# A change to a kernel

A Trainium2 kernel in raw Bass. Each change is traced through the code before it is run; then its result is given, and at the end why.

## The inputs

From the reference program:

~~~python
D_MODEL = 1024
BATCH = 1
SEQ = 1024
DEPTH = 1
CTX_LEN = 256
GRID_W = 64
MIX_WIDTH = D_MODEL
HY_WIDTH = MIX_WIDTH // 2
HG_WIDTH = MIX_WIDTH - HY_WIDTH
HG_HEADS = 4
HG_HEAD_DIM = HG_WIDTH // HG_HEADS
HY_ORDER = 2
HY_SHORT = 3
HY_BANDS = 16
HY_POS_DIM = 2 * HY_BANDS + 1
HY_FILTER_HIDDEN = 64
HY_DECAY_TARGET = 1e-2
HY_FAST_DECAY = 0.3
HY_SLOW_DECAY = 1.5
HY_WINDOW_SHIFT = 0.05
CHUNK = 64
N_EXPERTS = 16
CAPACITY_FACTOR = 2
EXPERT_FF = 2 * D_MODEL
IN_COLS = 3 * HY_WIDTH + 5 * HG_WIDTH
EPS = 1e-6
DEPTH_2 = 2
MIX_W = D_MODEL
FOURIER_W = MIX_W // 4
FOURIER_GROUPS = 4
FOURIER_GD = FOURIER_W // FOURIER_GROUPS
POOL_W = MIX_W // 4
POOL_WINDOWS = (2, 4, 8, 16)
POOL_GD = POOL_W // len(POOL_WINDOWS)
ATTN_W = MIX_W - FOURIER_W - POOL_W
QK_DIM = 64
V_DIM = 2 * QK_DIM
N_HEADS = ATTN_W // V_DIM
QK_W = N_HEADS * 2 * QK_DIM
Q_BLOCK = 128
ROPE_THETA = 10000.0
A_OFF = 0
B_OFF = A_OFF + FOURIER_W
Q_OFF = B_OFF + POOL_W
K_OFF = Q_OFF + QK_W
def setup_inputs(seed=0):
    out = dict(first_inputs(seed))
    for name, value in second_inputs(seed + 1).items():
        if name != "x":
            out[name + "_2"] = value
    return out
def setup_inputs(seed=0):
    import zlib
    import numpy as np
    out = dict(_drawn_inputs(seed))
    spreads = {}
    factors = {'ctx': 8.0,
     'c_ctx': 8.0,
     'hy_conv_b': 5.138,
     'hy_pos_b1': 3.801,
     'hy_freq1': 8.0,
     'hy_pos_b2': 3.218,
     'hy_freq2': 8.0,
     'hy_norm_g': 5.101,
     'hg_lb': 5.534,
     'hg_norm_g': 7.145,
     'norm2_g': 4.88,
     'ctx_2': 2.706,
     'norm_g_2': 4.217,
     'qk_norm_g_2': 8.0,
     'lam_vecs_2': 8.0,
     'subln_g_2': 7.177}
    for name, (base, spread) in spreads.items():
        noise = np.random.default_rng([zlib.crc32(name.encode()), seed]).standard_normal(out[name].shape)
        drawn = base * np.exp(spread * noise) if base else spread * noise
        out[name] = jnp.asarray(drawn.astype(out[name].dtype))
    for name, factor in factors.items():
        out[name] = (out[name] * factor).astype(out[name].dtype)
    return out
~~~

## The kernel

This version passes the check below. Parts that the changes do not touch are left out, as marked.

~~~python
import math
from contextlib import ExitStack, contextmanager
import concourse.bass as bass
import numpy as np
from concourse import mybir
F32 = mybir.dt.float32
F32R = mybir.dt.float32r
BF16 = mybir.dt.bfloat16
U32 = mybir.dt.uint32
ALU = mybir.AluOpType
ACT = mybir.ActivationFunctionType
AX = mybir.AxisListType.X
P = 128
D = 1024
KD = D // P
SEQ = 1024
NT = SEQ // P
CTX = 256
NC_ = CTX // P
TOK = SEQ + CTX
BANK = 512
GRID = 64
EPS = 1e-6
HY = 512
# ... lines 25 to 41 left out
        self.sem, self.n = sem, 0
# ... lines 43 to 48 left out
        self.sem, self.base = sem, 0
    def at(self, k):
        return self.base + 16 * k
    def close(self, k):
        self.base += 16 * k
class Core:
    def __init__(self, nc, io, tap):
        self.nc, self.io, self.tap = nc, io, tap
# ... lines 57 to 61 left out
        self.load = [Lane(self.sem(f"load_done_{i}")) for i in range(12)]
# ... lines 63 to 76 left out
        self.core, self.nc, self.name = core, core.nc, name
# ... lines 78 to 82 left out
    def sb(self, name, shape, dt=F32):
        return self.stack.enter_context(self.nc.sbuf_tensor(f"{self.name}_{name}", shape, dt))
# ... lines 85 to 88 left out
        core = self.core
# ... lines 90 to 93 left out
    def dma_sem(self, name):
        return self.core.sem(f"{self.name}_{name}")
    @contextmanager
    def block(self):
        core = self.core
        mine, core.used_sems = core.used_sems, []
# ... lines 100 to 114 left out
        self.high, self.low = st.sb(name + "_high", shape, F32R), st.sb(name + "_low", shape, F32R)
# ... lines 116 to 122 left out
    at, n = {}, 0
    for name, k in vec:
        at[name] = n
# ... lines 126 to 133 left out
def stage_mods(core, ahead_w, ahead_x):
    nc, io = core.nc, core.io
# ... lines 136 to 138 left out
    with Stage(core, "mods") as st:
# ... lines 140 to 143 left out
        raw = [st.sb(f"raw{i}", [P, KD, BANK]) for i in range(RING)]
# ... lines 145 to 152 left out
        high, low = st.sem("high"), st.sem("low")
        halves = [slice(0, KD // 2), slice(KD // 2, KD)]
# ... lines 155 to 161 left out
        with st.block() as block:
# ... lines 163 to 204 left out
            def _(act):
# ... lines 206 to 210 left out
                for i in range(len(groups)):
# ... lines 212 to 214 left out
                    for c in halves:
                        nc.scalar.activation(w[i % RP].high[:, c, :], raw[i][:, c, :], ACT.Copy).then_inc(high, 1)
# ... lines 217 to 267 left out
class Vectors:
# ... lines 269 to 271 left out
        self.core, self.nc = core, core.nc
        self.jobs = [("col", g) for g in self.COLS] + [("row", g) for g in self.ROWS] + [("late", i) for i in range(LATE_EARLY)]
        self.N, self.NC, self.NR = len(self.jobs), len(self.COLS), len(self.ROWS)
        self.raw = [st.sb(f"vec{i}", [P, KD // 2, BANK]) for i in range(self.SLOTS)]
# ... lines 276 to 290 left out
        j, half = divmod(h, 2)
# ... lines 292 to 299 left out
    def load_biases(self, sp):
        for to, g in self.bias_of:
            sp.dma_start(to, self.core.io["ada_b"][0][g * BANK:(g + 2) * BANK].partition_broadcast(2)).then_inc(self.biases, 16)
    def add(self, dve, q):
        j, c = divmod(q, self.STEPS)
        kind, _ = self.jobs[j]
# ... lines 306 to 327 left out
        kind, _ = self.jobs[j]
# ... lines 329 to 349 left out
        core, c0 = self.core, 4 * self.COLS[0]
# ... lines 351 to 367 left out
    def copy(self, act, j):
# ... lines 369 to 371 left out
        self.nc.scalar.activation(self.rows[r % 2], self.row_bank[r % 2][0:2, :], ACT.Copy).then_inc(self.copied, 1)
    def store(self, sp, j):
        r = j - self.NC
        kind, g = self.jobs[j]
        if kind == "row":
            sp.wait_ge(self.biased, r + 1)
            to = self.core.mod_rows[0][:, g * BANK:(g + 1) * BANK]
        else:
            sp.wait_ge(self.copied, r - self.NR + 1)
            to = late_rows(self.core, g)
        sp.dma_start(to, self.rows[r % 2]).then_inc(self.kept[r % 2].sem, 16)
# ... lines 383 to 385 left out
    def close(self):
        for r in range(2):
            self.kept[r].close((self.N - self.NC) // 2)
class NextRows:
    STEPS, SLOTS, FINISH = 4, 4, 5
    def __init__(self, core, st, x, whole, spent, staged, banks):
        self.core, self.nc = core, core.nc
        self.N = len(LATE) - LATE_MID
        self.raw = [t.rearrange("p (k n) -> p k n", n=BANK) for t in x]
# ... lines 395 to 397 left out
        self.high, self.low = ([t[:, 4 * v:4 * v + 4, :].rearrange("p h t -> p (h t)") for v in range(2)] for t in staged)
# ... lines 399 to 408 left out
    def split_high(self, act, j):
# ... lines 410 to 412 left out
        for v in range(2):
            self.nc.scalar.activation(self.high[v], self.acc[j % 2][v], ACT.Copy).then_inc(self.highs, 1)
# ... lines 415 to 445 left out
    def finish(self, pe, j):
# ... lines 447 to 450 left out
        to = self.bank[j % 2][0:2, :]
# ... lines 452 to 457 left out
    def copy(self, act, j):
# ... lines 459 to 463 left out
        self.nc.scalar.activation(self.rows[j % 2], self.bank[j % 2][0:2, :], ACT.Copy).then_inc(self.copied, 1)
# ... lines 465 to 473 left out
        self.core, self.nc = core, core.nc
# ... lines 475 to 479 left out
        io = self.core.io
# ... lines 481 to 503 left out
        for part in (TWO_PI_HI, TWO_PI_LO):
# ... lines 505 to 512 left out
class LateMods:
    RING, ROWS, N = 2, 2, LATE_MID
    def __init__(self, core, st, rows):
        self.core, self.nc = core, core.nc
        self.raw = [st.sb(f"raw{i}", [P, KD, BANK]) for i in range(self.RING)]
# ... lines 518 to 535 left out
    def copy(self, act, j):
# ... lines 537 to 539 left out
        self.nc.scalar.activation(self.rows[j % self.ROWS][:, :], self.bank[j % 2][0:2, :], ACT.Copy).then_inc(self.copied, 1)
# ... lines 541 to 547 left out
    def close(self):
        for r in range(self.RING):
            self.lane[r].close(len(range(r, self.N - LATE_EARLY, self.RING)))
        for r in range(self.ROWS):
            self.kept[r].close(len(range(r, self.N - LATE_EARLY, self.ROWS)))
def stage_front(core, name, segs, order, groups, rope=None, space=None, late=None, given=None, follow=False, mod=None,
                ahead=None, filter_inputs=None, vectors=False):
    nc, io = core.nc, core.io
# ... lines 556 to 564 left out
    for i, (g, _) in enumerate(jobs):
# ... lines 566 to 579 left out
    RX, RS, NB, KP = 4, 6, 4, 4
    with Stage(core, name) as st:
# ... lines 582 to 600 left out
        whole = [whole0 if ahead and i == 0 else st.sb(f"whole{i}", [P, KD, P]) for i in range(2)]
# ... lines 602 to 604 left out
        (rms_done, xn_done, turned, out_a, out_v, split, done, copied_a, copied_v, high, low, w_free) = (
            st.sem(k) for k in ("rms", "xn", "turned", "out_a", "out_v", "split", "product", "copied_a", "copied_v",
                                "high", "low", "w_free"))
# ... lines 608 to 657 left out
        with st.block() as block:
# ... lines 659 to 739 left out
            def _(pool):
                def low_of(t):
                    for half, moved in enumerate((out_a, out_v)):
                        pool.wait_ge(moved, t + 1)
                        c = slice(4 * half, 4 * half + 4)
                        hi, lo = (v[:, c, tiles[t][3]] for v in (hT.high, hT.low))
                        nc.gpsimd.tensor_tensor(lo, whole[t % 2][:, c, :], hi.bitcast(F32), ALU.subtract).then_inc(split, 1)
# ... lines 747 to 762 left out
                def part(b):
# ... lines 764 to 806 left out
            def _(act):
# ... lines 808 to 814 left out
                def measure(t):
                    if rescaled_tile(t):
                        act.wait_ge(rescaled, t - FIRST + 1)
                        src, to = x2[t % 2], x[t % RX][:, :]
                    else:
                        x_loaded(act, t)
                        src, to = x[t % RX][:, :], passed
# ... lines 822 to 824 left out
                def modulate(t):
# ... lines 826 to 833 left out
                    nc.scalar.activation(hT.high[:, 0:4, at], whole[t % 2][:, 0:4, :], ACT.Copy).then_inc(out_a, 1)
                def split_high(g, k):
# ... lines 836 to 841 left out
                    nc.scalar.activation(w.high[:, k, :], raw[:, k, :], ACT.Copy).then_inc(high, 1)
                def evacuate(i):
# ... lines 844 to 847 left out
                    nc.scalar.activation(out[o % RS][:, 0:m], bank[i % NB][:, 0:m], ACT.Copy).then_inc(copied_a, 1)
# ... lines 849 to 859 left out
                def place(c):
                    if c >= 2:
                        act.wait_ge(core.hstore[RS + c % 2].sem, core.hstore[RS + c % 2].at(stores_of(c % 2, c)))
                    for v in range(units[c + 1] - units[c]):
# ... lines 864 to 866 left out
                        if v < 2:
                            nc.scalar.activation(staged[c % 2][0][:, 4 * v:4 * v + 4, :], src, ACT.Copy).then_inc(rplaced, 1)
                        else:
                            nc.scalar.activation(staged[c % 2][1][0:QK, 0:HM:2, :], src[0:QK, :, :], ACT.Copy)
                            nc.scalar.activation(staged[c % 2][1][QK:P, 1:HM:2, :], src[QK:P, :, :], ACT.Copy).then_inc(rplaced, 1)
                def key_high(b):
# ... lines 873 to 875 left out
                    nc.scalar.activation(stacked[b % 2].bitcast(F32R), y[b % 2].unsqueeze(2).to_broadcast([P, HM, 2, QK]),
                                         ACT.Copy).then_inc(keyed, 1)
# ... lines 878 to 1140 left out
        self.raw = [rest[:, i * SEQ:(i + 1) * SEQ] for i in range(HY_RAW)]
# ... lines 1142 to 1151 left out
    raw, lane = hyena_raw(core, i)
# ... lines 1153 to 1155 left out
    nc, raw = core.nc, hyena_raw(core, i)[0]
# ... lines 1157 to 1161 left out
def hyena_fold(core, n, tile, natural):
    half = SEQ // 2
    add, sub = core.hyena_start.fold[n % 2]
    lo, hi = tile[:, 1:half], tile[:, SEQ - 1:half:-1] if natural else tile[:, half + 1:SEQ]
# ... lines 1166 to 1169 left out
def stage_filter(core, name="filter"):
    nc, io = core.nc, core.io
    HF = NT // 2
    RS = 6
    with Stage(core, name) as st:
# ... lines 1175 to 1179 left out
        w_high, w_low = (st.sb(k, [P, 2, 2, HY], F32R) for k in ("w_high", "w_low"))
        lag0 = st.sb("lag0", [P, 2])
        fold = [[st.sb(f"sum{o}", [P, NT, HY]), st.sb(f"dif{o}", [P, NT, HY])] for o in range(2)]
        whole, first = [st.sb(f"abs{i}", [P, 2, HY]) for i in range(2)], [st.sb(f"first{i}", [P, HY]) for i in range(2)]
# ... lines 1184 to 1193 left out
        core.hyena_start = start = HyenaStart(core)
# ... lines 1195 to 1197 left out
        with st.block() as block:
# ... lines 1199 to 1266 left out
            def _(act):
                act.wait_ge(core.load[8].sem, core.load[8].at(2))
                nc.scalar.activation(wave_high[HFF:P, :], wave[HFF:P, :], ACT.Copy).then_inc(high, 1)
                nc.scalar.activation(hs[0:HFF, :], wave[0:HFF, :], ACT.Copy).then_inc(high, 1)
                for o in range(2):
                    act.wait_ge(wfold, o + 1)
                    nc.scalar.activation(w_high[:, o, :, :], w_fold[:, o, :, :], ACT.Copy).then_inc(whigh, 1)
# ... lines 1274 to 1281 left out
            def _(pool):
                core.pool(pool, nc.gpsimd.memset(ones[:, :], 1.0))
                nc.gpsimd.memset(w_low[HFF:P, :, :, :].bitcast(F32), 0.0).then_inc(ones_set, 1)
# ... lines 1285 to 1298 left out
            def _(dve):
# ... lines 1300 to 1319 left out
                def size(o, j):
# ... lines 1321 to 1323 left out
                    to = a if j else acc[o][:, :]
# ... lines 1325 to 1337 left out
                def scale(i):
# ... lines 1339 to 1341 left out
                    for odd in range(2):
                        dve.wait_ge(spec, 2 * i + odd + 1)
                        to = eo[odd][i % 2][:, :]
# ... lines 1345 to 1392 left out
        at = [0]
# ... lines 1394 to 1413 left out
def stage_hyena(core, name="hyena"):
    nc, io = core.nc, core.io
# ... lines 1416 to 1419 left out
    with Stage(core, name) as st:
# ... lines 1421 to 1425 left out
        at = [0]
# ... lines 1427 to 1451 left out
        ring, turning = [(2, 4, 6), (2, 4, 0)], (0, 6)
# ... lines 1453 to 1470 left out
        with st.block() as block:
# ... lines 1472 to 1491 left out
            def _(pool):
                core.stored(pool, core.hstore[0:6])
                nc.gpsimd.memset(ones[:, :], 1.0).then_inc(ones_set, 1)
                for o in range(2):
# ... lines 1496 to 1503 left out
                    for f in range(FT):
                        F, Q = o * FT + f, o * (FT - 1) + f
# ... lines 1506 to 1531 left out
            def _(act):
                def head_gates(act):
# ... lines 1534 to 1539 left out
                    nc.scalar.activation(head.q, head.q, ACT.Copy, scale=float(P) ** -0.5).then_inc(hg_q, 1)
# ... lines 1541 to 1559 left out
                def place_u(m):
                    c = m % CH
                    for s in range(2):
                        act.wait_ge(turned, 2 * m + s + 1)
                        nc.scalar.activation(u[s][:, :, c * P:(c + 1) * P],
                                             bank[turning[m // CH] + s][:, :].rearrange("p (j c) -> p j c", c=P),
                                             ACT.Copy).then_inc(u_ready, 1)
# ... lines 1567 to 1573 left out
                def copy_half(n):
# ... lines 1575 to 1578 left out
                    nc.scalar.activation(copied[n % 2], odd[:, :], ACT.Copy).then_inc(half_copied, 1)
# ... lines 1580 to 1598 left out
                def copy_result(n):
# ... lines 1600 to 1604 left out
                    nc.scalar.activation(copied[n % 2], result(n)[1][:, :], ACT.Copy).then_inc(b_copied, 1)
# ... lines 1606 to 1770 left out
            def _(dve):
# ... lines 1772 to 1785 left out
                def part(n):
# ... lines 1787 to 1840 left out
                def finish(n):
# ... lines 1842 to 1844 left out
                    to = x if o else mix[c]
# ... lines 1846 to 1938 left out
def stage_hgrn(core, name="hgrn"):
    nc, io = core.nc, core.io
    H, TL = HG_HEADS, NT + NC_
    ORDER = [[NT + c for c in range(NC_)] + list(range(NT)), [NT + c for c in reversed(range(NC_))] + list(reversed(range(NT)))]
# ... lines 1943 to 1949 left out
    with Stage(core, name) as st:
        v = st.sb("v", [P, TL, BANK])
        mask = st.sb("mask", [P, 4 * NB, P])
        S = [[st.sb(f"s{d}{i}", [P, NT, P]) for d in range(2)] for i in range(2)]
# ... lines 1954 to 1977 left out
        core.out_first = dead[:, 0:BANK].rearrange("p (h c) -> p h c", c=P), dead[:, BANK:2 * BANK]
# ... lines 1979 to 1982 left out
        def halves(tile, side, l, u):
# ... lines 1984 to 1999 left out
        with st.block() as block:
# ... lines 2001 to 2035 left out
            def _(act):
# ... lines 2037 to 2045 left out
                def queries(h):
                    act.wait_ge(core.load[2 + h % 2].sem, core.load[2 + h % 2].at((h + 1) // 2))
                    core.act(act, nc.scalar.activation(q_[h % 2][:, :, :], q_[h % 2][:, :, :], ACT.Silu))
                    nc.scalar.activation(q_[h % 2][:, :, :], q_[h % 2][:, :, :], ACT.Copy, scale=float(P) ** -0.5).then_inc(qscaled, 1)
# ... lines 2050 to 2080 left out
                def kt_copy(h, k):
# ... lines 2082 to 2086 left out
                    nc.scalar.activation(kt[n % 2][:, 0:m, :], bank[turn_bank(n)][:, 0:m * P].rearrange("p (s k) -> p s k", k=P),
                                         ACT.Copy).then_inc(kts, 1)
                def o_copy(h, t):
# ... lines 2090 to 2093 left out
                    nc.scalar.activation(ob[n % 4][:, :], bank[3 + 2 * (n % 2)][:, 0:P], ACT.Copy).then_inc(ocopied, 1)
# ... lines 2095 to 2222 left out
            def _(dve):
# ... lines 2224 to 2261 left out
                def exponents(u, j):
# ... lines 2263 to 2265 left out
                    if side == 0:
                        nc.vector.tensor_tensor(pieces(j, u), middles(side, l, u), halves(KX, side, l, u), ALU.add).then_inc(dd, 1)
                    else:
                        nc.vector.tensor_tensor(pieces(j, u), halves(X, side, l, u), middles(side, l, u), ALU.subtract).then_inc(dd, 1)
# ... lines 2270 to 2274 left out
                def carry_state(h, k):
                    n = h * NSB + k
                    dve.wait_ge(ds, n + 1)
                    for j, s in enumerate(batch(k)):
                        d, i = divmod(s, STEPS)
                        new = bank[6 + n % 2][:, j * P:(j + 1) * P]
                        to = s0[:, :] if i == 0 else S[h % 2][d][:, ORDER[d][i + 1], :]
# ... lines 2282 to 2384 left out
def stage_mix_norm(core, raw, yo, hT, logits, name="mixout"):
    nc, io = core.nc, core.io
    H = HG_HEADS
    WP = 4
    RY, RX = 3, 4
    with Stage(core, name) as st:
# ... lines 2391 to 2400 left out
        w_raw = [raw[0][:, i * 2 * D:(i + 1) * 2 * D].rearrange("p (k n) -> p k n", n=BANK) for i in range(2)]
# ... lines 2402 to 2407 left out
        hyena, gain, rooted, silu, gated, turned, placed, done, added, w_high, w_low, y_high, y_low = (
# ... lines 2409 to 2412 left out
        with st.block() as block:
            @block.sync
            def _(sp):
# ... lines 2416 to 2427 left out
                def load_w(p):
                    half, part = divmod(p, 2)
                    if p >= 2:
                        sp.wait_ge(w_low, p - 1)
                    sp.dma_start(w_raw[p % 2], io["w_out"][0][part * BANK:(part + 1) * BANK, half * BANK:(half + 1) * BANK].rearrange(
# ... lines 2433 to 2453 left out
            def w_piece(p):
                half, part = divmod(p, 2)
                k, c = slice(4 * part, 4 * part + 4), slice(half * BANK, (half + 1) * BANK)
                return w_raw[p % 2], w.high[:, k, c], w.low[:, k, c]
            @block.scalar
            def _(act):
# ... lines 2460 to 2471 left out
                def place(t):
                    act.wait_ge(turned, t + 1)
                    nc.scalar.activation(yT[:, 4:8, t * P:(t + 1) * P],
                                         bank[0][:, :].rearrange("p (k t) -> p k t", t=P), ACT.Copy,
# ... lines 2476 to 2478 left out
                    if t >= RY:
                        act.wait_ge(done, 2 * (t - RY + 1))
                    nc.scalar.activation(y[t % RY].high[:, :, :], yT[:, :, t * P:(t + 1) * P], ACT.Copy).then_inc(y_high, 1)
# ... lines 2482 to 2493 left out
                for p in range(WP):
                    act.wait_ge(core.load[8 + p % 2].sem, core.load[8 + p % 2].at(p // 2 + 1))
                    raw_, hi, _ = w_piece(p)
                    nc.scalar.activation(hi, raw_, ACT.Copy).then_inc(w_high, 1)
# ... lines 2498 to 2511 left out
            def _(pe):
# ... lines 2513 to 2540 left out
                for t in range(NT):
                    if 1 <= t < NT - 1:
                        turn(t + 1)
                    pe.wait_ge(y_low, t + 1)
                    for half in range(2):
# ... lines 2546 to 2548 left out
                        for k in range(KD):
                            if n < 2 and k % 4 == 0:
                                pe.wait_ge(w_low, 2 * n + k // 4 + 1)
                            part = k // 4
                            last = product(nc, bank[1 + 2 * (n % 2) + part][:, :], y[t % RY][:, k, :],
# ... lines 2554 to 2566 left out
            def _(dve):
# ... lines 2568 to 2578 left out
                def results(t):
# ... lines 2580 to 2582 left out
                    for half in range(2):
                        n = 2 * t + half
                        c = slice(half * BANK, (half + 1) * BANK)
# ... lines 2586 to 2605 left out
                for p in range(WP):
                    dve.wait_ge(w_high, p + 1)
                    raw_, hi, lo = w_piece(p)
                    nc.vector.tensor_tensor(lo, raw_, hi.bitcast(F32), ALU.subtract).then_inc(w_low, 1)
# ... lines 2610 to 2622 left out
            def _(pool):
                def low(t):
                    pool.wait_ge(y_high, t + 1)
                    nc.gpsimd.tensor_tensor(y[t % RY].low[:, :, :], yT[:, :, t * P:(t + 1) * P],
                                            y[t % RY].high[:, :, :].bitcast(F32), ALU.subtract).then_inc(y_low, 1)
# ... lines 2628 to 2639 left out
        for j in range(2):
            core.load[j].close(NT // 2)
            core.load[2 + j].close(NT // 2)
            core.load[8 + j].close(WP // 2)
# ... lines 2644 to 2649 left out
def load_piece(core, sp, raw, n):
    e, i = divmod(n, UNITS)
    if i < 2 * FG:
        side, r = divmod(i, 4)
        which, part = divmod(r, 2)
        w = core.io["exp_w3" if which else "exp_w1"][0][e]
        src = w[part * BANK:(part + 1) * BANK, side * D:(side + 1) * D]
# ... lines 2657 to 2661 left out
def stage_router(core, scores, raw, late, first, name="router"):
    nc, io = core.nc, core.io
    ROUNDS, HT, RH, TURN = CAP // 8, NT // 2, 4, 12
    with Stage(core, name) as st:
# ... lines 2666 to 2672 left out
        over, same = st.sb("over", [P, NT, E], BF16), st.sb("same", [P, NT, E], BF16)
# ... lines 2674 to 2687 left out
        with st.block() as block:
# ... lines 2689 to 2722 left out
            def _(pe):
# ... lines 2724 to 2754 left out
                for e in range(E):
                    pe.wait_ge(onehot, e + 1)
                    to = small[:, 0:6] if e == 0 else picks[:, 6 * e:6 * e + 6]
                    for t in range(NT):
                        last = nc.tensor.matmul(to, hot[e % RH][:, :, t], tv[:, t, e, :], start=(t == 0), stop=(t == NT - 1))
# ... lines 2760 to 2770 left out
            def _(act):
# ... lines 2772 to 2776 left out
                for s in range(2):
                    x, hi, _ = first.half(raw, s)
                    nc.scalar.activation(hi, x, ACT.Copy).then_inc(first.high, 1)
                for half in range(2):
# ... lines 2781 to 2786 left out
                    c = slice(4 * half, 4 * half + 4)
                    nc.scalar.activation(first.xgT.high[:, c, :], first.xw[:, c, :], ACT.Copy).then_inc(xhigh, 1)
            @block.vector
            def _(dve):
# ... lines 2791 to 2824 left out
                x, hi, lo = first.half(raw, 0)
                nc.vector.tensor_tensor(lo, x, hi.bitcast(F32), ALU.subtract).then_inc(first.low, 1)
# ... lines 2827 to 2849 left out
                for half in range(2):
                    dve.wait_ge(xhigh, half + 1)
                    c = slice(4 * half, 4 * half + 4)
# ... lines 2853 to 2855 left out
def stage_moe(core, raw, yo, first, late, follow, name="moe"):
    nc, io = core.nc, core.io
    RW, RP = len(raw), 3
    with Stage(core, name) as st:
# ... lines 2860 to 2864 left out
        high, low, xplaced = first.high, first.low, first.xplaced
# ... lines 2866 to 2870 left out
        core.last_scatter = last_scatter
# ... lines 2872 to 2877 left out
        with st.block() as block:
# ... lines 2879 to 2889 left out
            def _(pool):
# ... lines 2891 to 2896 left out
                def split_x(e):
                    for half in range(2):
                        pool.wait_ge(xwhole, 2 * e + half + 1)
                        c = slice(4 * half, 4 * half + 4)
# ... lines 2901 to 2919 left out
            def _(pe):
# ... lines 2921 to 2930 left out
                def up_piece(e, i):
                    side, r = divmod(i, 4)
                    which, part = divmod(r, 2)
                    n, u = e * 2 + side, e * UNITS + i
                    if part == 0 and n:
# ... lines 2936 to 2939 left out
                    for kk in range(4):
                        if kk % 2 == 0:
                            pe.wait_ge(low, 2 * u + kk // 2 + 1)
                        k = 4 * part + kk
# ... lines 2944 to 2986 left out
            def half_piece(u, s):
                c = slice(s * KD * BANK // 2, (s + 1) * KD * BANK // 2)
                return raw[u % RW][:, c], w[u % RP].high[:, c], w[u % RP].low[:, c]
            @block.scalar
            def _(act):
                def split_high(u):
# ... lines 2993 to 2997 left out
                    for s in range(2):
                        x, hi, _ = half_piece(u, s)
                        nc.scalar.activation(hi, x, ACT.Copy).then_inc(high, 1)
# ... lines 3001 to 3009 left out
                def place_h(n):
                    act.wait_ge(hturn, n + 1)
                    f = n % FG
                    nc.scalar.activation(hidT.high[:, 4 * f:4 * f + 4, :],
                                         bank[4 + n % 2][:, :].rearrange("p (k t) -> p k t", t=P),
                                         ACT.Copy).then_inc(hhigh, 1)
# ... lines 3016 to 3034 left out
            def _(dve):
                def split_low(u):
                    if u >= E * UNITS:
                        return
                    for s in range(0 if u else 1, 2):
                        dve.wait_ge(high, 2 * u + s + 1)
                        x, hi, lo = half_piece(u, s)
                        nc.vector.tensor_tensor(lo, x, hi.bitcast(F32), ALU.subtract).then_inc(low, 1)
# ... lines 3043 to 3048 left out
                def result(e):
# ... lines 3050 to 3052 left out
                    for half in range(2):
                        c = slice(half * BANK, (half + 1) * BANK)
# ... lines 3055 to 3086 left out
def stage_attend(core, l, tiles_q, y_att, ahead, name):
    nc, io = core.nc, core.io
# ... lines 3089 to 3091 left out
    LAG, PAIR = 3, 2
# ... lines 3093 to 3105 left out
    with Stage(core, name) as st:
# ... lines 3107 to 3120 left out
        with st.block() as block:
# ... lines 3122 to 3144 left out
            def _(pe):
                def score(i, m):
                    h, t, k0, k1 = items[i]
                    hb, tok = h % 2, slice(t * P, (t + 1) * P)
# ... lines 3149 to 3153 left out
                    for c in range(0, blocks(i) * P, BANK):
                        n = min(BANK, blocks(i) * P - c)
                        key = slice(k0 * P + c, k0 * P + c + n)
# ... lines 3157 to 3172 left out
                def values(i, s):
# ... lines 3174 to 3176 left out
                    g, part = r // PAIR, 2 * (r % PAIR) + s
                    h, i0 = groups[g]
                    k0, n = items[i0][2], blocks(i0)
                    if part == 0:
# ... lines 3181 to 3184 left out
                    for b in range(n * part // 4, n * (part + 1) // 4):
                        last = nc.tensor.matmul(value_bank[:, 0:PAIR * P], v[h % 2][:, k0 + b, :], pT[g % 2][:, b, :],
                                                start=(b == 0), stop=(b == n - 1))
                    if part == 3:
# ... lines 3189 to 3200 left out
            def _(act):
# ... lines 3202 to 3208 left out
                def place(i, s):
# ... lines 3210 to 3217 left out
                    nc.scalar.activation(pT[g % 2][:, b0:b0 + n, col:col + P],
                                         turn_bank[:, 0:n * P].rearrange("p (b t) -> p b t", t=P), ACT.Copy).then_inc(placed, 1)
# ... lines 3220 to 3271 left out
                        nc.vector.reciprocal(rinv[:, i - 1, :], sums[:, i - 1, :]).then_inc(inverted, 1)
                    if i == 1:
                        lam_difference()
                    if 2 <= i <= N + 1:
                        mix(i - 2)
                    if i < N:
                        bound(i, 1)
                    if i == 0:
                        lam_products()
        for j in range(2):
            core.load[j].close(HEADS2 // 2)
        for j in range(4):
            core.load[2 + j].close(3 * HEADS2 // 2)
def load_out_weights(core, sp, l, raw, p):
    half, part = divmod(p, 2)
    sp.dma_start(raw[p % 2][:, :, :], core.io["w_out_2"][l][part * BANK:(part + 1) * BANK, half * BANK:(half + 1) * BANK].rearrange(
        "(k p) n -> p k n", p=P)).then_inc(core.load[3 + p % 2].sem, 16)
def stage_mix2(core, l, segs, a, tab, y_att, y_mix, raw, name):
    nc, io = core.nc, core.io
    TL = sum(n for _, n in segs)
    W = TL * P
    PADL, PADR = 16, 8
    RQ = 4
    with Stage(core, name) as st:
        eo = [st.sb(f"eo{i}", [P, 2, BANK]) for i in range(2)]
        tabc = [st.sb(f"tabc{i}", [P, NC_, CTX]) for i in range(2)]
        F = [[st.sb(f"f{cs}{c}", [P, W]) for c in range(2)] for cs in range(2)]
        dft = [st.sb("dcos", [P, P]), st.sb("dsin", [P, P])]
        wf, wp = st.sb("wf", [P, 2, P]), st.sb("wp", [P, 2, P])
        M = [st.sb("m_cos", [P, 2, P]), st.sb("m_sin", [P, 2, P])]
# ... lines 3302 to 3330 left out
        with st.block() as block:
            @block.sync
            def _(sp):
# ... lines 3334 to 3339 left out
                for g in range(4):
                    r = slice((g % 2) * 64, (g % 2) * 64 + 64)
# ... lines 3342 to 3355 left out
                for p in range(len(raw)):
                    load_out_weights(core, sp, l, raw, p)
# ... lines 3358 to 3443 left out
            def _(act):
# ... lines 3445 to 3455 left out
                for i, (cs, c, t0, nt) in enumerate(fjobs):
                    act.wait_ge(fdone, i + 1)
                    u_ = 2 * cs + c
                    if t0 < NT:
                        if u_ >= 2:
                            act.wait_ge(combined, u_ - 1)
                        to, n = eo[u_ % 2][:, 0 if t0 == 0 else 1, :], BANK
                    else:
                        to, n = F[cs][c][:, SEQ:W], CTX
                    nc.scalar.activation(to, bank[1 + i % 3][:, 0:n], ACT.Copy).then_inc(fcopied, 1)
# ... lines 3466 to 3468 left out
                    if i == 3:
# ... lines 3470 to 3474 left out
                        core.act(act, nc.scalar.activation(M[0][:, :, :], mm[:, 0, :, :], ACT.Copy))
                        nc.scalar.activation(M[1][:, :, :], mm[:, 1, :, :], ACT.Copy, scale=-1.0).then_inc(mcopied, 1)
# ... lines 3477 to 3482 left out
            def _(dve):
# ... lines 3484 to 3498 left out
                for i, (j, t0, nt) in enumerate(seg_u):
# ... lines 3500 to 3513 left out
                    if j == 0:
                        step(take(slice(0, 64), s1, 0))
                        double(s2, s1, 2)
                        take(slice(64, 128), s2, 1).then_inc(pool_done, 1)
                    else:
                        double(s2, s1, 2)
                        double(s1, s2, 4)
                        step(take(slice(0, 64), s1, 3))
                        double(s2, s1, 8)
                        take(slice(64, 128), s2, 7).then_inc(pool_done, 1)
# ... lines 3524 to 3545 left out
        core.load[8].close(1)
def stage_out2(core, l, halves, raw, space, rows, following, name):
    nc, io = core.nc, core.io
    n_tiles = len(rows)
    WP = 4
    RY = 3
    with Stage(core, name) as st:
        w = Parts(st, "w", [P, KD, D])
        y = [Parts(st, f"y{i}", [P, KD, P]) for i in range(RY)]
# ... lines 3555 to 3569 stand in the diff
                sp.dma_start(gate_bias[:, :], io["b_mod_2"][l, 2 * D:3 * D].partition_broadcast(P)).then_inc(gates, 16)
                for t, (src, _, _) in enumerate(rows):
                    if t >= 3:
# ... lines 3573 to 3618 stand in the diff
                for n in range(2 * n_tiles):
                    t, half = divmod(n, 2)
                    c = slice(half * BANK, (half + 1) * BANK)
                    dve.wait_ge(done, n + 1)
                    dve.wait_ge(core.load[t % 3].sem, core.load[t % 3].at(t // 3 + 1))
                    if t >= 3:
                        dve.wait_ge(core.store[t % 3].sem, core.store[t % 3].at(t // 3))
                    nc.vector.tensor_tensor(out[t % 3][:, c], bank[n % 8][:, :], gate[rows[t][2]][:, c],
                                            ALU.mult).then_inc(scaled, 1)
                    dve.wait_ge(scaled, n + 1)
                    nc.vector.tensor_tensor(out[t % 3][:, c], out[t % 3][:, c], x[t % 3][:, c], ALU.add).then_inc(added, 1)
            @block.gpsimd
            def _(pool):
                def low(t):
                    for j in range(2):
                        pool.wait_ge(y_high, 2 * t + j + 1)
                        c = slice(4 * j, 4 * j + 4)
                        nc.gpsimd.tensor_tensor(y[t % RY].low[:, c, :], halves[j][:, :, t * P:(t + 1) * P],
                                                y[t % RY].high[:, c, :].bitcast(F32), ALU.subtract).then_inc(y_low, 1)
                low(0)
                for t, (_, dst, _) in enumerate(rows):
                    if t + 1 < n_tiles:
                        low(t + 1)
                    pool.wait_ge(added, 2 * t + 2)
                    pool.dma_start(dst, out[t % 3][:, :]).then_inc(core.store[t % 3].sem, 16)
                for j in range(3):
                    pool.wait_ge(core.store[j].sem, core.store[j].at(len(range(j, n_tiles, 3))))
        for j in range(2):
            core.load[3 + j].close(WP // 2)
        for j in range(3):
            core.load[j].close(len(range(j, n_tiles, 3)))
            core.store[j].close(len(range(j, n_tiles, 3)))
def build_program(nc, io, out, tap=None, upto=99):
    core = Core(nc, io, tap)
    with core.stack:
        core.ident = core.keep("ident", [P, P])
        core.col_a, core.col_b = core.keep("col_a", [P, N_A]), core.keep("col_b", [P, N_B])
        core.col_c = core.keep("col_c", [HFF, 4])
        core.lb = core.keep("lb", [P, 2, 8])
        core.mod1 = core.keep("mod1", [P, 48, 2])
        core.mod2 = [core.keep(f"mod2_{l}", [P, 24, 2]) for l in range(2)]
        core.sc = [core.keep(f"sc{i}", [P, 8]) for i in range(7)]
        core.eps, core.silu = core.keep("eps", [P, 1]), core.keep("silu", [P, 32])
        core.hy_rms, core.hy_rstd = core.keep("hy_rms", [P, NT]), core.keep("hy_rstd", [P, NT])
        core.moe_idx, core.moe_gate = core.keep("moe_idx", [P, E], U32), core.keep("moe_gate", [P, E])
        core.mod_rows = [core.dram("mod_rows1", [2, 48 * P]), core.dram("mod_rows2", [2, 24 * P]),
                         core.dram("mod_rows3", [2, 24 * P])]
# ... lines 3666 to 3669 left out
    io = core.io
    core.hy_wave = core.dram("hy_wave", [HFF, SEQ])
    with Stage(core, "first") as st:
        raw, x = st.sb("raw", [P, KD, BANK]), [st.sb(f"x{i}", [P, D]) for i in range(4)]
# ... lines 3674 to 3680 left out
def run_first_projection(core, given):
    io = core.io
    win, (wave, w0, w1, skips) = given
    core.filter_in = win, wave, [w[:, :].rearrange("p (s c) -> p s c", s=2) for w in (w0, w1)], [
        skips[:, o * HY:(o + 1) * HY] for o in range(2)]
    def filter_inputs(sp):
        for r in range(2):
            rows = slice(r * HFF, (r + 1) * HFF)
# ... lines 3689 to 3695 left out
    core.proj_t = core.dram("proj_t", [24 * P, TOK])
    core.vg = core.dram("vg", [TOK, 2 * BANK])
# ... lines 3698 to 3714 left out
    core.spectra = core.dram("spectra", [2, 2, SEQ, HY])
    stage_filter(core)
def run_hyena(core, out):
    core.mix_t = core.dram("mix_t", [D, SEQ])
    stage_hyena(core)
def run_hgrn(core, out):
    core.hg_o = core.dram("hg_o", [SEQ, HG_HEADS * P])
    stage_hgrn(core)
class FirstExpert:
# ... lines 3724 to 3730 left out
        self.gathered, self.xturn, self.xwhole, self.xplaced, self.high, self.low = (
            core.sem("moe_" + k) for k in ("gathered", "x_turned", "x_whole", "x_placed", "high", "low"))
    def half(self, raw, s):
        c = slice(s * KD * BANK // 2, (s + 1) * KD * BANK // 2)
        return raw[0][:, c], self.w.high[:, c], self.w.low[:, c]
def run_moe(core, out):
    core.x1 = core.dram("x1", [SEQ, D])
    core.xn2 = core.dram("xn2", [SEQ, D])
    core.scattered = core.sem("moe_scattered")
    core.shared = Stage(core, "shared")
    with Stage(core, "first_head") as sf:
        core.head_parts = [sf.sb(k, [P, 2, TOK], F32R) for k in ("q", "k_high", "k_low")]
        core.head_v = sf.sb("v", [P, NT + NC_, P])
    core.z = core.shared.sb("z", [P, ZN])
    with Stage(core, "moe_w") as sw:
        raw = [core.z[:, ZN - KD * BANK:ZN], core.z[:, 0:KD * BANK], sw.sb("raw2", [P, KD * BANK])]
# ... lines 3747 to 3774 left out
        self.raw = raw[0][:, :].rearrange("p (k n) -> p k n", n=BANK)
# ... lines 3776 to 3781 left out
def load_front_weights(core, sp, raw, w, p):
    c = slice(2 * p, 2 * p + 2)
    sp.dma_start(raw[:, c, :], w[2 * p * P:(2 * p + 2) * P, :].rearrange("(k p) n -> p k n", p=P)
                 ).then_inc(core.load[4 + p].sem, 16)
def load_mod_rows(core, sp, l, to):
    row, bias = to
# ... lines 3788 to 3791 left out
def run_second_front(core, l, space=None, given=None, ahead=None, mod=None):
    io = core.io
    nctx = NC_ if l == 0 else 0
    if l == 0:
        core.x2 = core.dram("x2", [SEQ, D])
        core.x3, core.ctx3 = core.dram("x3", [SEQ, D]), core.dram("ctx3", [CTX, D])
        core.a_tok, core.b_t = core.dram("a_tok", [TOK, 256]), core.dram("b_t", [256, TOK])
        core.v_tok = core.dram("v_tok", [TOK, BANK])
        core.q_parts, core.k_high, core.k_low = (core.dram(k, [2 * HEADS2, P, TOK]) for k in ("q_parts", "k_high", "k_low"))
        core.gate_t = core.dram("gate_t", [D, TOK])
# ... lines 3802 to 3866 left out
def tables():
# ... lines 3868 to 3881 left out
    lo, hi = math.log(1e-2) / 1.5, math.log(1e-2) / 0.3
    deltas = np.abs(np.linspace(lo, hi, HY, dtype=f32))
# ... lines 3884 to 3937 left out
~~~

## The check

Each version is built for the chip and then run in the instruction-level simulator with its race detector on. The run must end, and the outputs must be finite and agree with the reference within bounds. A version can fail by a data race, a semaphore race, a deadlock, NaN or inf, wrong values, a read of memory that it has not written, or a refusal by the build. The simulator fills memory that was never written with NaN and refuses most reads of bytes that still belong to an earlier tile.

## Change 1, to the kernel above

~~~diff
--- before.py
+++ after.py
@@ -3555,15 +3555,17 @@
         parts = [space[:, i * D:(i + 1) * D] for i in range(8)]
         gate, x, out = parts[0:2], parts[2:5], parts[5:8]
         gate_bias = st.sb("gate_bias", [P, D])
+        third = st.sb("w_third", [P, 4, BANK])
+        w_raw = [raw[0][:, :, :], raw[1][:, :, :], third[:, :, :], raw[0][:, :, :]]
         bank = st.banks(8)
         gates, done, scaled, added, w_high, w_low, y_high, y_low = (st.sem(k) for k in (
             "gates", "product", "scaled", "added", "w_high", "w_low", "y_high", "y_low"))
         with st.block() as block:
             @block.sync
             def _(sp):
-                for p in range(2, WP):
-                    sp.wait_ge(w_low, p - 1)
-                    load_out_weights(core, sp, l, raw, p)
+                load_out_weights(core, sp, l, w_raw, 2)
+                sp.wait_ge(w_low, 2)
+                load_out_weights(core, sp, l, w_raw, 3)
                 for v in range(2):
                     sp.dma_start(gate[v][:, :], core.mod_rows[1 + l][v, 2 * D:3 * D].partition_broadcast(P)
                                  ).then_inc(gates, 16)
@@ -3573,46 +3575,55 @@
                         sp.wait_ge(added, 2 * (t - 2))
                     sp.dma_start(x[t % 3][:, :], src).then_inc(core.load[t % 3].sem, 16)
                     if t == 3:
-                        sp.wait_ge(w_low, WP)
+                        sp.wait_ge(w_low, 2 * WP)
                     following(sp, t)
-            def w_piece(p):
+            def w_piece(p, s):
                 half, part = divmod(p, 2)
-                k, c = slice(4 * part, 4 * part + 4), slice(half * BANK, (half + 1) * BANK)
-                return raw[p % 2][:, :, :], w.high[:, k, c], w.low[:, k, c]
+                k, c = slice(4 * part + 2 * s, 4 * part + 2 * s + 2), slice(half * BANK, (half + 1) * BANK)
+                return w_raw[p][:, 2 * s:2 * s + 2, :], w.high[:, k, c], w.low[:, k, c]
             @block.scalar
             def _(act):
                 def high(t):
                     if t >= RY:
                         act.wait_ge(done, 2 * (t - RY + 1))
                     for j in range(2):
-                        nc.scalar.activation(y[t % RY].high[:, 4 * j:4 * j + 4, :], halves[j][:, :, t * P:(t + 1) * P],
-                                             ACT.Copy).then_inc(y_high, 1)
-                high(0)
+                        high_half(t, j)
+                def high_half(t, j):
+                    nc.scalar.activation(y[t % RY].high[:, 4 * j:4 * j + 4, :], halves[j][:, :, t * P:(t + 1) * P],
+                                         ACT.Copy).then_inc(y_high, 1)
                 for p in range(WP):
-                    act.wait_ge(core.load[3 + p % 2].sem, core.load[3 + p % 2].at(p // 2 + 1))
-                    raw_, hi, _ = w_piece(p)
-                    nc.scalar.activation(hi, raw_, ACT.Copy).then_inc(w_high, 1)
-                for t in range(1, n_tiles):
+                    for s in range(2):
+                        if p == 0:
+                            high_half(0, s)
+                        if s == 0:
+                            act.wait_ge(core.load[3 + p % 2].sem, core.load[3 + p % 2].at(p // 2 + 1))
+                        raw_, hi, _ = w_piece(p, s)
+                        nc.scalar.activation(hi, raw_, ACT.Copy).then_inc(w_high, 1)
+                    if p == 1:
+                        high(1)
+                for t in range(2, n_tiles):
                     high(t)
             @block.tensor
             def _(pe):
                 for n in range(2 * n_tiles):
                     t, half = divmod(n, 2)
-                    pe.wait_ge(y_low, 2 * t + 2)
                     if n >= 8:
                         pe.wait_ge(scaled, n - 7)
                     for k in range(KD):
-                        if n < 2 and k % 4 == 0:
-                            pe.wait_ge(w_low, 2 * n + k // 4 + 1)
+                        if k % 4 == 0:
+                            pe.wait_ge(y_low, 2 * t + k // 4 + 1)
+                        if n < 2 and k % 2 == 0:
+                            pe.wait_ge(w_low, 4 * n + k // 2 + 1)
                         last = product(nc, bank[n % 8][:, :], y[t % RY][:, k, :], w[:, k, half * BANK:(half + 1) * BANK],
                                        k == 0, k == KD - 1)
                     last.then_inc(done, 1)
             @block.vector
             def _(dve):
                 for p in range(WP):
-                    dve.wait_ge(w_high, p + 1)
-                    raw_, hi, lo = w_piece(p)
-                    nc.vector.tensor_tensor(lo, raw_, hi.bitcast(F32), ALU.subtract).then_inc(w_low, 1)
+                    for s in range(2):
+                        dve.wait_ge(w_high, 2 * p + s + 1)
+                        raw_, hi, lo = w_piece(p, s)
+                        nc.vector.tensor_tensor(lo, raw_, hi.bitcast(F32), ALU.subtract).then_inc(w_low, 1)
                 dve.wait_ge(gates, 48)
                 for v in range(2):
                     core.dve(dve, nc.vector.tensor_tensor(gate[v], gate[v], gate_bias[:, :], ALU.add))
~~~

### Trace

**Step 1. Hunks in order.**
- Hunk 1, allocation: adds `third = st.sb("w_third", [P, 4, BANK])`, and a four-entry list `w_raw` of raw[0], raw[1], third, raw[0].
- Hunk 1, sync: the loop over p = 2, 3 with `sp.wait_ge(w_low, p - 1)` becomes load 2 with no wait, then `sp.wait_ge(w_low, 2)`, then load 3. Both calls pass `w_raw`. Semaphores: `core.load[3]`, `core.load[4]`, `w_low`.
- Hunk 2, sync: the wait at t == 3 goes from `WP` to `2 * WP`.
- Hunk 2, `w_piece(p, s)`: half pieces of two k rows, read from `w_raw[p]`.
- Hunk 2, scalar: the first activations are reordered, with two `w_high` increments per p.
- Hunk 2, tensor: finer waits on `y_low` and `w_low`.
- Hunk 2, vector: two subtractions per p, `w_low` reaching 8.

**Step 2. Which buffer does load 2 fill?** The call is `load_out_weights(core, sp, l, w_raw, 2)`. The helper lies outside every hunk and is printed as `sp.dma_start(raw[p % 2][:, :, :], ...)`. Its parameter `raw` is now the list `w_raw`. With p = 2 the index is 0, so the destination is `w_raw[0]`, which is raw[0]. It is not `third`. With p = 3 the index is 1, so the destination is `w_raw[1]`, which is raw[1]. The readers index differently: `w_piece(2, s)` reads `w_raw[2]` = `third`, and `w_piece(3, s)` reads `w_raw[3]` = raw[0]. The helper and the readers disagree for both late pieces.

**Step 3. What orders load 2 against the readers of piece 0?** Piece 0 sits in raw[0], loaded in `stage_mix2` by `for p in range(len(raw)): load_out_weights(core, sp, l, raw, p)`. In `stage_out2` it is read by:
- scalar, p = 0, s = 0 and 1: `nc.scalar.activation(hi, raw_, ACT.Copy)` with raw_ = raw[0][:, 0:2, :], then [:, 2:4, :];
- vector, p = 0: `nc.vector.tensor_tensor(lo, raw_, hi.bitcast(F32), ALU.subtract)` on the same slices.

Before the change, `sp.wait_ge(w_low, 1)` stood before load 2, and `w_low` = 1 meant that both the high copy and the low subtraction of piece 0 had finished. That wait is gone. Load 2 is now the first instruction of the sync body. The scalar queue starts with `high_half(0, 0)`, then `act.wait_ge(core.load[3].sem, core.load[3].at(1))`. That wait asks for load 0 only, so nothing in it holds the read behind load 2, and nothing holds load 2 behind the read.

Timing supports an overlap. By the Trainium skill's DMA page a transfer has about 2 µs of fixed cost, and this one moves 128 × 8 KiB = 1 MiB. `high_half(0, 0)` covers 512 elements per partition, well under 1 µs at 0.83 ns each, and the raw[0] read follows directly. The write of raw[0] and the scalar read of raw[0] are therefore in flight together, with no semaphore between them. The vector reads of raw[0] are exposed in the same way. This is a data race, present in the first instructions of the stage.

**Step 4. Is the semaphore of load 2 sound on its own?** `core.load[3]` counts load 0 and load 2. The scalar wait at(1) asks for base + 16. Whether load 0 was awaited at the end of `stage_mix2` lies in left-out lines, so it is not settled here whether increments of load 2 could also help meet that wait. The removed `w_low` wait used to guarantee that load 0 was complete. This is a second exposure, less certain than step 3.

**Step 5. Load 3.** `sp.wait_ge(w_low, 2)` now counts halves: vector increments are p0s0 = 1, p0s1 = 2, p1s0 = 3, p1s1 = 4. At 2 all of raw[0] has been split, but raw[1] has not. For a destination of raw[0] the wait would be right. The destination found in step 2 is raw[1], whose reads by p = 1 end only at `w_low` = 4. So load 3 can also write raw[1] while scalar and vector still read piece 1. This is another race from the same index.

**Step 6. Who writes `third`?** Its only mentions are the allocation and `w_raw[2]`. No DMA targets it. Scalar at p = 2, s = 0 waits for `core.load[3].at(2)`, which load 2 meets, then reads `third[:, 0:2, :]`, unwritten memory. Up to this read raw[0] has already been touched by both sides: scalar p = 0 precedes p = 2 on the in-order scalar queue. The unwritten read is certain, but later than the overlap of step 3.

**Step 7. Remaining scalar order.** Scalar issues y high (0,0), w(0,0), y(0,1), w(0,1), w(1,0), w(1,1), `high(1)` with y_high 3 and 4, then p = 2 and 3, then t = 2 onward. RY = 3, so t = 1 and 2 need no `done`. At t = 3 the wait is `done` ≥ 2, given by products 0 and 1. Those need `w_low` up to 8, whose scalar inputs are already issued. No cycle arises.

**Step 8. Tensor counts.** At n = 0, k = 0, 2, 4, 6 wait for `w_low` 1, 2, 3, 4: half 0, part 0 then part 1. At n = 1 they wait for 5 to 8. Piece p = 2 * half + part has values 2p + 1 and 2p + 2, so these agree. `y_low` waits 2t + 1 at k = 0 and 2t + 2 at k = 4 match the two increments of Pool's `low(t)`. The last trip, n = 2 * n_tiles - 1, reaches 2 * n_tiles, the total. PSUM reuse keeps `scaled` ≥ n - 7.

**Step 9. Vector, sync and space.** Vector waits `w_high` 2p + s + 1, from 1 to 8, matching scalar. Sync's t == 3 wait of 8 equals the last `w_low`. The slices are [P, 2, BANK] on both sides, and the operands lie in SBUF. `third` adds 8 KiB per partition. The full SBUF total cannot be formed from printed lines.

**Step 10. Weighing.** The counts are consistent, but the helper's `p % 2` sends load 2 into raw[0], unguarded, while piece 0 is being read. That overlap is met first and is expected on every ordinary schedule. The shared load semaphore is a less certain fault at nearly the same place. The read of unwritten `third` follows two pieces later. A failed build over space remains a small possibility. The forecast is a data race on raw[0].

Verdict before the run: it fails with a data race (chance of passing: 2 in 100).

### Result

The version failed with a data race.

~~~text
RaceCondition: Single-core race (core 0)
WRITE(shared_z) without proper synchronization with prior op WRITE(shared_z) that updates load_done_3 to 288, but this WRITE only waited on load_done_3 >= 272. Both are SDMA packets (numbered per (queue, engine) ring, over the whole run, in the order their producers registered them): prior is packets on HWDGE queue of SP (qSPDynamicHW) engines 0,1,2,3,4,5,6,7,8,9,10,11,12,13,14,15 (#701 on engine 0); current is packets on HWDGE queue of SP (qSPDynamicHW) engines 0,1,2,3,4,5,6,7,8,9,10,11,12,13,14,15 (#703 on engine 0): same ring (engine 0), but no packet from #701 up to (not including) #703 ca [cut]
Prior Instruction I-25349 :  SP DMACopy out=[dt.float32@shared_z_set+5120:[[9216, 128], [512, 4], [1, 512]]] in=[dt.float32@in_w_out_2_set:[[1024, 128], [131072, 4], [1, 512]]] queue=qSPDynamicHW mode=Copy oob_is_err=True cce_op=AluOpType.bypass single_packet=False ant_dge_precooked=True  update:S[load_done_3]+=16
Current Instruction I-25866 :  SP DMACopy out=[dt.float32@shared_z_set+5120:[[9216, 128], [512, 4], [1, 512]]] in=[dt.float32@in_w_out_2_set+512:[[1024, 128], [131072, 4], [1, 512]]] queue=qSPDynamicHW mode=Copy oob_is_err=True cce_op=AluOpType.bypass single_packet=False ant_dge_precooked=True  update:S[load_done_3]+=16
~~~

## Trying a fix

Steps 2 and 4 found it: I-25349 is load 0, reaching 288; I-25866 is load 2, sent into the same raw[0] after only 272. The cut message concerns those writes. Repair needs w_raw[2:] for destinations, plus steady `core.load[3]` and `core.load[4]` counts before each late load.

~~~diff
--- before.py
+++ after.py
@@ -3564,7 +3564,9 @@
             @block.sync
             def _(sp):
-                load_out_weights(core, sp, l, w_raw, 2)
+                sp.wait_ge(core.load[3].sem, core.load[3].at(1))
+                load_out_weights(core, sp, l, w_raw[2:], 2)
                 sp.wait_ge(w_low, 2)
-                load_out_weights(core, sp, l, w_raw, 3)
+                sp.wait_ge(core.load[4].sem, core.load[4].at(1))
+                load_out_weights(core, sp, l, w_raw[2:], 3)
                 for v in range(2):
                     sp.dma_start(gate[v][:, :], core.mod_rows[1 + l][v, 2 * D:3 * D].partition_broadcast(P)
~~~

Index 0 of w_raw[2:] is `third` and index 1 is raw[0], as the readers expect. `w_low` 2 frees raw[0], and each at(1) wait orders the later increment after the counted one, so the scalar waits stay sound. Both early loads come from the previous stage, so no cycle arises. The allocation is unchanged and already built. The remaining risk is an earlier access to the bytes of `third` in left-out lines, which seems small. Chance of passing: 88 in 100.

The patched version passed the check.

The pass bears out both parts, destinations and counts, taken together; neither `at(1)` wait was tested alone, and the patched version was not run on a chip. It cures the fault and keeps `third`, the half pieces and a load 2 free of `w_low`. It gives up the overlap of load 2 with load 0, which a semaphore of its own for `third` would allow. The forecast's remaining risk rested on left-out lines.

## Why change 1 failed

The deciding rule is in the Trainium skill's DMA page: sharing an engine or queue does not order a later DMA's write after an earlier DMA's write, and only the full completion count shows that the first has landed. Before the change, the removed `sp.wait_ge(w_low, p - 1)` gave that proof, since the low half of piece 0 follows its high half, which waits `at(1)`.

A chip is harmed too: piece 2 overwrites piece 0, and `third` is never filled (not run).

The trace in hindsight. Step 2 decided it: `p % 2` aims load 2 at raw[0].

Step 10 is false in "That overlap is met first": the reported pair is load 0's write against load 2's write, not a write against scalar's read. Step 3 listed only readers.

Step 5 is false in "For a destination of raw[0] the wait would be right": 2 frees the bytes, but load 3 also increments `load_done_4`, and 2 does not show that load 1 has landed. The patched version adds the `at(1)` wait on `core.load[4]`.

Step 4 left open whether load 0 had been awaited; the message settles that SP had not waited for it. Its doubt about the shared count is real for load 2 as well: that increment was ordered neither after scalar's wait nor after load 0's increments. The faults of steps 5 and 6 were not reported; the patched version has neither, nor step 4's.

To carry over. When a change hands a new buffer list to an existing load helper and drops a wait, check how the helper indexes the list, and whether the dropped wait also proved that the earlier load into that buffer, or on that semaphore, was complete.
